# A change to a kernel

A Trainium2 kernel in raw Bass. Each change is traced through the code before it is run; then its result is given, and at the end why.

## The inputs

From the reference program:

~~~python
D_MODEL = 2048
BATCH = 1
SEQ = 512
DEPTH = 1
DEC_BATCH = 8
DEC_SEQ = 1
PAST_LEN = 512
PAGE_SIZE = 128
ATTN_HEADS = 8
ATTN_HEAD_DIM = 128
IDX_HEADS = 16
IDX_HEAD_DIM = 64
TOPK_MAX = 256
Q_BLOCK = 128
RET_HEADS = 8
RET_DK = 128
RET_DV = 128
RET_CHUNK = 128
ROPE_BASE = 10000.0
D_FF = 4 * D_MODEL
EPS = 1e-6
MIX_WIDTH = ATTN_HEADS * ATTN_HEAD_DIM + RET_HEADS * RET_DV
PROJ_SPLITS = (ATTN_HEADS * ATTN_HEAD_DIM, ATTN_HEAD_DIM, ATTN_HEAD_DIM,
               IDX_HEADS * IDX_HEAD_DIM, IDX_HEAD_DIM, IDX_HEADS,
               RET_HEADS * RET_DK, RET_HEADS * RET_DK, RET_HEADS * RET_DV, RET_HEADS * RET_DV)
PROJ_WIDTH = sum(PROJ_SPLITS)
kernel_name = 'dsa_retention_parallel_hybrid_step'
_drawn_inputs = setup_inputs
def setup_inputs(seed: int = 0) -> dict:
    key = jax.random.key(seed)
    ks = jax.random.split(key, 17)
    n_pages = PAST_LEN // PAGE_SIZE
    used = DEC_BATCH * n_pages
    n_pool = used + max(1, used // 4)
    f32 = jnp.float32
    gamma = 1.0 - jnp.exp2(-5.0 - jnp.arange(RET_HEADS, dtype=f32))
    ret_std = jnp.sqrt(1.0 / (1.0 - gamma ** 2)) * (RET_DK ** -0.5)
    page_table = jax.random.permutation(ks[6], n_pool)[:used].reshape(DEC_BATCH, n_pages).astype(jnp.int32)
    return {
        'x_prompt': jax.random.normal(ks[0], (BATCH, SEQ, D_MODEL), f32),
        'x_sample': jax.random.normal(ks[1], (DEC_BATCH, DEC_SEQ, D_MODEL), f32),
        'cache_k': jax.random.normal(ks[2], (n_pool, PAGE_SIZE, ATTN_HEAD_DIM), f32),
        'cache_v': jax.random.normal(ks[3], (n_pool, PAGE_SIZE, ATTN_HEAD_DIM), f32),
        'cache_idx_k': jax.random.normal(ks[4], (n_pool, PAGE_SIZE, IDX_HEAD_DIM), f32),
        'state_ret': jax.random.normal(ks[5], (DEC_BATCH, RET_HEADS, RET_DK, RET_DV), f32) * ret_std[None, :, None, None],
        'page_table': page_table,
        'norm1_g': 1.0 + 0.02 * jax.random.normal(ks[7], (D_MODEL,), f32),
        'w_in': jax.random.normal(ks[8], (D_MODEL, PROJ_WIDTH), f32) * (D_MODEL ** -0.5),
        'idx_k_norm_g': 1.0 + 0.02 * jax.random.normal(ks[9], (IDX_HEAD_DIM,), f32),
        'idx_k_norm_b': 0.02 * jax.random.normal(ks[10], (IDX_HEAD_DIM,), f32),
        'w_out': jax.random.normal(ks[11], (MIX_WIDTH, D_MODEL), f32) * (MIX_WIDTH ** -0.5),
        'norm2_g': 1.0 + 0.02 * jax.random.normal(ks[12], (D_MODEL,), f32),
        'w_up': jax.random.normal(ks[13], (D_MODEL, D_FF), f32) * (D_MODEL ** -0.5),
        'w_down': jax.random.normal(ks[14], (D_FF, D_MODEL), f32) * (D_FF ** -0.5),
        'final_norm_g': 1.0 + 0.02 * jax.random.normal(ks[15], (D_MODEL,), f32),
    }
def setup_inputs(seed=0):
    import zlib
    import numpy as np
    out = dict(_drawn_inputs(seed))
    spreads = {}
    factors = {'norm2_g': 3.364, 'final_norm_g': 2.733}
    for name, (base, spread) in spreads.items():
        noise = np.random.default_rng([zlib.crc32(name.encode()), seed]).standard_normal(out[name].shape)
        drawn = base * np.exp(spread * noise) if base else spread * noise
        out[name] = __import__('jax').numpy.asarray(drawn.astype(out[name].dtype))
    for name, factor in factors.items():
        out[name] = (out[name] * factor).astype(out[name].dtype)
    return out
~~~

## The kernel

This version passes the check below. Parts that the changes do not touch are left out, as marked.

~~~python
from contextlib import ExitStack, contextmanager
import concourse.bass as bass
from concourse import mybir
P = 128
D = 2048
KT = D // P
NP_, NS = 512, 8
T = NP_ + NS
HT = T // 2
QB = NP_ // P
NH = 8
IH, ID = 16, 64
TOPK = 128
PAGES = 4
CL = PAGES * P
CW = CL + 2
# ... lines 17 to 19 left out
EPS = 1e-6
MASKED = -1e30
TAKEN = -3.0e38
OFF_QA, OFF_KA, OFF_VA, OFF_QI = 0, 1024, 1152, 1280
OFF_KI, OFF_QR, OFF_KR, OFF_VR, OFF_GR = 2304, 2384, 3408, 4432, 5456
KIWI = ID + IH
RING = 4
TILE_QI, TILE_QA, TILE_VA, TILE_HEAD, TILE_OUT, TILE_MLP = 2, 10, 18, 19, 51, 67
TAKEN0 = 2
UNITS = 2 * TILE_MLP + NCHUNK * (2 * CH + KT)
LAST_TILE, LAST_UNIT = TILE_MLP + 24 * (NCHUNK - 1), UNITS - 2 * CH - KT
# ... lines 31 to 36 left out
def unit_of(tile):
    return 2 * tile
class Chain:
    def __init__(self, eng, sem):
        self.eng, self.sem, self.n, self.at = eng, sem, 0, 0
    def __call__(self, ins):
# ... lines 43 to 48 stand in the diff
        with self.eng.Fori(0, count) as i:
            self.at, self.n = at + i * per, n
            yield i
            assert self.n - n == per, f"{self.n - n} steps in a round, not {per}"
        self.at, self.n = at, n + count * per
def build(nc, x_prompt, x_sample, cache_k, cache_v, cache_idx_k, state_ret, page_table, norm1_g, w_in,
          idx_k_norm_g, idx_k_norm_b, w_out, norm2_g, w_up, w_down, final_norm_g, shapes_const, rotary, decay,
          y_p, y_s, k_p, v_p, ik_p, rs_p, k_s, v_s, ik_s, rs_s):
    ctx = ExitStack()
    with ctx:
        BASE = 16512
        def at(name, offset, shape, dt=F32):
            return nc.alloc_sbuf_tensor_at(name, shape, dt, offset=BASE + offset)
        def sem(name):
            return ctx.enter_context(nc.semaphore(name))
        a_hi = at("a_hi", 0, [P, KT, T], F32R)
# ... lines 65 to 72 left out
        x_in = at("x_in", M0, [P, QB, D])
        kpages = at("kpages", M0, [P, NS * PAGES, P])
        vpages = at("vpages", M0 + 16640, [P, NS * PAGES, P])
        R0 = 140800
        xr = at("xr", R0, [P, KT, T])
        qi = at("qi", R0, [P, 8, T])
        qa = at("qa", R0 + 16640, [P, NH, T])
        ipages = at("ipages", R0 + 16640, [P, NS * PAGES, ID])
# ... lines 81 to 99 left out
        for name, shape, dt, nbytes in (
                ("const", [P, 368], F32, 1472), ("ones", [P, P], F32, 512), ("gcol", [P, 48], F32, 192),
                ("rb", [P, T], F32, 2080), ("kt", [P, T], F32, 2080), ("vtok", [P, QB, P], F32, 2048),
                ("vs", [NS, P], F32, 512), ("kit", [P, T], F32, 2080), ("wi", [P, 5, IH], F32, 320),
                ("am", [P, QB - 1, NP_], BF16, 3072), ("st", [P, 96], F32, 384), ("pt_i", [1, 32], I32, 128)):
# ... lines 105 to 108 left out
        const, ones, gcol, rb, kt, vtok, vs, kit, wi, am, st, pt_i = small.values()
        assert o <= 188960
        kit_o = at("kit_o", 174080 + AM_OFFSET, [P, NP_])
        cs = at("cs", 188960, [P, 2, T])
        H0 = 193120
        xs_in = at("xs_in", H0, [NS, D])
        graw = at("graw", H0 + 8192, [48, P])
        lng = at("lng", H0 + 8704, [P, 2, ID])
        rdiag = at("rdiag", H0 + 11296, [P, 5, P])
# ... lines 118 to 120 left out
        kiwi = at("kiwi", H0 + 11296, [KIWI, T])
# ... lines 122 to 124 left out
        score = at("score", H0, [P, QB - 1, NP_])
        score_s = at("score_s", H0 + 6144, [NS, CW])
# ... lines 127 to 150 left out
        ident, cmask = const[:, 0:P], const[:, P:2 * P]
        zeta, gamma = const[:, 256:288].rearrange("p (k h) -> p k h", h=NH), const[:, 288:296]
        expand, fold = const[0:NS, 296:360], const[0:64, 360:368]
        g1, g2, gf = gcol[:, 0:16], gcol[:, 16:32], gcol[:, 32:48]
        G = ctx.enter_context(nc.psum_tensor("product", [P, 4, 512], F32))
        B = ctx.enter_context(nc.psum_tensor("banks", [P, 4, 512], F32))
        def pair(p, rows=P):
            return G[0:rows, 2 * p:2 * p + 2, 0:HT]
        def halves(x):
            return x.rearrange("p (a b) -> p a b", a=2)
        def one(i):
            return bass.ds(i, 1)
        def row(x, i):
            return x[:, one(i), :].rearrange("p o n -> p (o n)")
        QOFF = [0, 128, 384, 768]
        KOFF = [0, 512, 896, 1152]
        xt_dram = nc.dram_tensor("x_transposed", (P, KT * T), F32).ap()
        s_raw = [sem(f"weights_loaded_{u}") for u in range(2)]
# ... lines 169 to 179 stand in the diff
        (s_pi, s_pk, s_pv, s_qis, s_st, s_sk, s_ss, s_sr, s_sw, s_scs, s_ams, s_qam, s_at, s_ak, s_aq, s_ax,
         s_nms, s_exps, s_ps, s_dg, s_apt, s_so) = (
            sem(n) for n in (
                "ipages_loaded", "kpages_loaded", "vpages_loaded", "sample_iq", "ipages_turned", "sample_ik",
                "sample_dots", "sample_relu", "sample_weighed", "sample_scores", "sample_mask", "sample_q",
                "kpages_turned", "sample_k", "sample_qk", "mask_spread", "sample_max", "sample_exp", "sample_p",
                "own_diag", "sample_p_turned", "sample_o"))
        (s_qc, s_swap, s_rq, s_rk, s_xp, s_xd, s_nm, s_exp, s_pn, s_dh, s_rs, s_rst, s_rso, s_rv, s_vbd, s_sq,
         s_th, s_hs, s_head) = (
            sem(n) for n in (
# ... lines 190 to 193 left out
        (s_t1h, s_t1p, s_t1, s_xb, s_n2, s_n2m, s_n2v, s_n2s, s_rb2, s_t2h, s_t2, s_b, s_nf, s_nfm, s_nfv, s_nfs, s_yt,
         s_yx, s_ye, s_out, s_rn, s_chain) = (
            sem(n) for n in (
# ... lines 197 to 199 left out
        s_fin = [sem("rows_scaled_vector"), sem("rows_scaled_scalar")]
        block = ctx.enter_context(nc.Block())
        @block.sync
        def _(sp):
            def load_unit(slot, n, src, cols=P):
                if not isinstance(n, int) or n >= 2:
                    sp.wait_ge(s_lo, n - 1)
# ... lines 207 to 235 stand in the diff
            load_unit(0, unit_of(TILE_VA), rows(w_in, 0, OFF_VA))
            load_unit(1, unit_of(TILE_VA) + 1, rows(w_in, 1, OFF_VA))
            with sp.Fori(0, NH) as i:
                for u in range(8):
                    off = (OFF_VR, OFF_QR, OFF_KR, OFF_GR)[u // 2]
                    load_unit(u % 2, unit_of(TILE_HEAD) + 8 * i + u, rows(w_in, u % 2, off + P * i))
                    if u == 4:
                        sp.wait_ge(s_head, i + 1)
                        sp.dma_start(dh[:, :], decay[one(i), :, :].rearrange("a p n -> (a p) n")).then_inc(s_dh, 16)
                        sp.wait_ge(s_rso, 16 * i + 16)
                        sp.dma_start(rs[:, :, :], state_ret[:, one(i), :, :].rearrange("b a d e -> d (b a) e")
                                     ).then_inc(s_rs, 16)
            with sp.Fori(0, KT // 2) as i:
# ... lines 249 to 259 left out
            sp.wait_ge(s_kvo, 64)
            sp.wait_ge(s_rst, 16 * NH + 16)
            sp.wait_ge(s_rso, 16 * NH + 16)
            for n, (s, count, tb, half) in enumerate(PIECES):
                sp.wait_ge(s_fin[s], count)
                cols = slice(half * D // 2, (half + 1) * D // 2)
                sp.dma_start(y_p[0, tb * P:(tb + 1) * P, cols], out_t[:, tb, cols]).then_inc(s_out, 16)
            sp.wait_ge(s_fin[1], ACT_PIECES + 1)
            sp.dma_start(y_s.rearrange("b o d -> (b o) d"), out_s[:, :]).then_inc(s_out, 16)
            sp.wait_ge(s_out, 16 * (2 * QB + 1))
        @block.gpsimd
        def _(pool):
# ... lines 272 to 278 left out
            def low_units(first, last):
                with pool.Fori(0, (last - first) // RING) as i:
                    for u in range(RING):
                        slot, raw = (first + u) % RING, u % 2
                        pool.wait_ge(s_hi, first + 4 * i + u + 1)
                        pool.wait_ge(s_raw[raw], 16 * (2 * i + (first + u) // 2 + 1))
# ... lines 285 to 293 left out
        def _(pe):
            def unit(n, slot, hi, lo, out, first, last, k0=0, cols=P, ready=None, ready_at=0):
                pe.wait_ge(s_lo, n + 1)
                for k in range(8):
                    if ready is not None:
                        if ready is s_t1:
                            pe.wait_ge(*((s_t1p, k0 + k + 1) if k0 + k < NH else (s_t1, k0 + k + 1 - NH)))
                        else:
                            pe.wait_ge(ready, ready_at + k0 + k + 1)
                    for part, (w, a) in enumerate(((w_hi, hi), (w_hi, lo), (w_lo, hi))):
                        for half in range(2):
                            last_mm = nc.tensor.matmul(
                                out[:, half, :], w[:, slot, k, 0:cols], a[:, k0 + k, half * HT:(half + 1) * HT],
                                start=(first and k == 0 and part == 0), stop=(last and k == 7 and part == 2))
                return last_mm
            def tile(m, m_static, n, base_unit, cols=P, ready=None, between=None):
                out = pair(m_static % 2)[0:cols]
                if m_static >= 2:
                    pe.wait_ge(s_evac, m - 1)
                a = unit(n, base_unit % RING, a_hi, a_lo, out, True, False, 0, cols, ready)
                a.then_inc(s_used, 1)
                if between:
                    between()
                b = unit(n + 1, (base_unit + 1) % RING, a_hi, a_lo, out, False, True, 8, cols, ready)
                b.then_inc(s_used, 1)
            def turn(out, x, n):
                return nc.tensor.transpose(out, x, ident[0:n, 0:n])
# ... lines 321 to 345 stand in the diff
                    last = turn(B[:, b, tb * rows_:(tb + 1) * rows_], src[:, tb * P:(tb + 1) * P], rows_)
                last.then_inc(s_y, 1)
                turn(B[0:NS, b + 1, 0:rows_], src[:, NP_:T], rows_).then_inc(s_y, 1)
            def turn_kiwi():
                pe.wait_ge(s_rbd, 1)
                turn_tokens(1, kiwi, KIWI, 1, 0)
            def turn_index_keys():
                pe.wait_ge(s_ln, 1)
                pe.wait_ge(s_yd, 4)
                for tb in range(QB):
                    last = turn(B[:, 0, tb * P:(tb + 1) * P], ki_dup[:, tb, :], P)
                last.then_inc(s_kit, 1)
                turn(B[:, 1, 0:NS], ki_dup[0:NS, 4, :], NS)
# ... lines 359 to 367 stand in the diff
                         unit_of(TILE_QI + 2 + u))
            qi_tile(6)
# ... lines 370 to 377 stand in the diff
                        pe.wait_ge(s_evac, TILE_QA)
                    mm(B[:, j % 4, 0:P * (b + 1)], qi[:, h // 2, b * P:(b + 1) * P],
                       (kit, kit_o)[h % 2][:, 0:P * (b + 1)]).then_inc(s_is, 1)
                    j += 1
            pe.wait_ge(s_pi, 16 * NS * PAGES)
            pe.wait_ge(s_qis, 1)
            for step in range(NS + 2):
                if step < NS:
                    if step >= 2:
                        pe.wait_ge(s_sk, step - 1)
                    for g in range(0, PAGES, 2):
                        last = turn(G[:, step % 2, g // 2 * P:(g // 2 + 1) * P],
                                    ipages[:, PAGES * step + g:PAGES * step + g + 2, :].rearrange("p a d -> p (a d)"), P)
# ... lines 391 to 406 left out
            pe.wait_ge(s_pk, 16 * NS * PAGES)
# ... lines 408 to 429 left out
            def turn_sample_probs():
# ... lines 431 to 435 left out
                mm(B[0:NS, 1, 0:64], fold, diag_s[:, :]).then_inc(s_apt, 1)
            tile(TILE_VA, TILE_VA, unit_of(TILE_VA), unit_of(TILE_VA), between=turn_sample_probs)
            pe.wait_ge(s_xd, TAKEN0)
            pe.wait_ge(s_pv, 16 * NS * PAGES)
# ... lines 440 to 445 left out
            mm(B[:, 1, 0:64], vs[:, :], pown_s[:, :]).then_inc(s_so, 1)
            with pe.Fori(0, NH) as i:
# ... lines 448 to 454 left out
                def values_and_scores():
# ... lines 456 to 461 left out
                    turn(B[0:NS, fill(1), 0:P], rv[:, NP_:T], P).then_inc(s_xp, 1)
# ... lines 463 to 466 left out
                def output_and_decay():
# ... lines 468 to 481 left out
                    turn(B[0:NS, fill(16), 0:P], rk[:, NP_:T], P).then_inc(s_xp, 1)
# ... lines 483 to 494 left out
                for j in range(2):
                    x = fill(17 + j)
                    pe.wait_ge(s_xd, e0 + TAKEN0 + 17)
                    mm(B[:, x, :], ks_tok[:, :], vbd[:, 4 * j:4 * j + 4, :]).then_inc(s_xp, 1)
# ... lines 499 to 512 left out
                for n, cols in enumerate((slice(0, NP_), slice(NP_, T))):
                    pe.wait_ge(s_sq, 2 * i + 1 + n)
                    mm(B[:, fill(22 + n), 0:cols.stop - cols.start], ones[:, :], rv[:, cols]).then_inc(s_xp, 1)
# ... lines 516 to 519 left out
            pe.wait_ge(s_n2, KT + 1)
# ... lines 521 to 527 left out
            def down(m0, n0, ready_at, t, u):
                pe.wait_ge(s_evac, m0 + CH + t - 1)
                unit(n0 + 16 + t, (unit_of(TILE_MLP) + u) % RING, b_hi, b_lo, pair((TILE_MLP + u) % 2), True, True,
                     ready=s_b, ready_at=ready_at).then_inc(s_used, 1)
            def turn_rows(f):
# ... lines 533 to 538 left out
                turn(B[0:NS, b + 1, 0:P], yt[:, f % 2, NP_:T], P).then_inc(s_yx, 1)
# ... lines 540 to 557 left out
            turn_rows(KT - 1)
        @block.scalar
        def _(act):
            def high(n, slot, raw, cols=P, first=False):
                act.wait_ge(s_raw[raw], 16 * (n // 2 + 1) if isinstance(n, int) else n)
                if not first:
                    act.wait_ge(s_used, n - 3)
                nc.scalar.copy(w_hi[:, slot, :, 0:cols], w_raw[:, raw, :, 0:cols]).then_inc(s_hi, 1)
            def high_at(base, four_i, u):
                act.wait_ge(s_raw[u % 2], 8 * four_i + 16 * ((base + u) // 2 + 1))
                act.wait_ge(s_used, four_i + base + u - 3)
# ... lines 569 to 606 stand in the diff
            act.wait_ge(s_lnv, 1)
            act_fn(st[:, 10:15], st[:, 5:10], ACT.Sqrt).then_inc(s_lns, 1)
            act.wait_ge(s_ln, 1)
            act.dma_start(ik_p[0].rearrange("(k p) d -> p k d", p=P), ki_dup[:, 0:QB, 0:ID]).then_inc(s_rst, 16)
# ... lines 611 to 620 stand in the diff
                    act_fn(relu_p[:, j % 2, 0:P * (b + 1)], B[:, j % 4, 0:P * (b + 1)], ACT.Relu).then_inc(s_rl, 1)
                    j += 1
            act.wait_ge(s_ss, NS)
# ... lines 624 to 632 stand in the diff
                    act.wait_ge(s_aq, b - 1)
                nc.scalar.copy(kt_b[:, b % 2, 0:CL], B[:, b % 2, :])
                nc.scalar.copy(kt_b[:, b % 2, CL:CL + 1], kt[:, NP_ + b:NP_ + b + 1]).then_inc(s_ak, 1)
            act.wait_ge(s_nms, 1)
            act_fn(p_s[:, :], p_s[:, :], ACT.Exp, bias=st[0:64, 42:43], accum_out=st[0:64, 43:44]).then_inc(s_exps, 1)
            for u in range(2):
                high(unit_of(TILE_HEAD) + 2 + u, (unit_of(TILE_HEAD) + 2 + u) % RING, u)
# ... lines 640 to 642 left out
            with act.Fori(0, NH) as i:
                base, i8 = unit_of(TILE_HEAD) + 4, 8 * i
# ... lines 645 to 652 left out
                for b in range(QB):
                    act.wait_ge(s_nm, 4 * i + b + 1)
                    n = slice(QOFF[b], QOFF[b] + P * (b + 1))
                    act_fn(p_h[:, n], p_h[:, n], ACT.Exp, bias=st[:, 25 + b:26 + b],
                           accum_out=st[:, 29 + b:30 + b]).then_inc(s_exp, 1)
# ... lines 658 to 668 left out
                act.wait_ge(s_evac, TILE_HEAD + 4 * i + 4)
                act_fn(t2[:, :], rg[:, :], ACT.Tanh, scale=0.5).then_inc(s_th, 1)
                act.wait_ge(s_xd, 24 * i + TAKEN0 + 20)
                act_fn(rv[:, 0:NP_], ro[:, 0:NP_], ACT.Square).then_inc(s_sq, 1)
                act.wait_ge(s_xd, 24 * i + TAKEN0 + 22)
                act_fn(rv[:, NP_:T], ro[:, NP_:T], ACT.Square).then_inc(s_sq, 1)
                act.dma_start(rs_p[0, one(i), :, :].rearrange("a d e -> (a d) e"), rst[:, :]).then_inc(s_rst, 16)
                act.dma_start(rs_s[:, one(i), :, :].rearrange("b a d e -> d (b a) e"), rs[:, :, :]).then_inc(s_rso, 16)
                act.wait_ge(s_xd, 24 * i + TAKEN0 + 24)
                act_fn(rk[:, :], rv[:, :], ACT.Sqrt).then_inc(s_hs, 1)
            act.wait_ge(s_used, unit_of(TILE_OUT))
            for k in range(KT):
                if k == KT - 1:
                    act.wait_ge(s_head, NH + 1)
                nc.scalar.copy(a_hi[:, k, :], mix[:, k, :]).then_inc(s_t1h, 1)
            act.dma_start(xr[:, :, :].rearrange("p k t -> p (k t)"), xt_dram).then_inc(s_xb, 16)
# ... lines 685 to 688 left out
            for k in range(KT):
                act_fn(a_hi[:, k, :], xr[:, k, :], ACT.Identity, scale=g2[:, k:k + 1]).then_inc(s_t2h, 1)
            act.wait_ge(s_n2v, 1)
            act_fn(ny[:, :], nv[:, :], ACT.Sqrt).then_inc(s_n2s, 1)
            first, last_down = unit_of(TILE_MLP) + 4, UNITS - KT
# ... lines 694 to 696 left out
            def rows_of(f):
# ... lines 698 to 700 left out
                nc.scalar.copy(out_s[:, f * P:(f + 1) * P], B[0:NS, b + 1, 0:P]).then_inc(s_ye, 1)
# ... lines 702 to 705 left out
            for f in range(KT - 5, KT):
                if f == KT - 1:
                    act.wait_ge(s_nfv, 1)
                    act_fn(st[:, 75:80], st[:, 70:75], ACT.Sqrt).then_inc(s_nfs, 1)
                rows_of(f)
            act.wait_ge(s_rn, 1)
            act.wait_ge(s_ye, KT)
            for s, _, tb, half in PIECES:
                if s == 1:
                    x = out_t[:, tb, half * D // 2:(half + 1) * D // 2]
                    act_fn(x, x, ACT.Identity, scale=st[:, 75 + tb:76 + tb]).then_inc(s_fin[1], 1)
            act_fn(out_s[:, :], out_s[:, :], ACT.Identity, scale=st[0:NS, 79:80]).then_inc(s_fin[1], 1)
        @block.vector
        def _(dve):
            v = nc.vector
            step = Chain(dve, s_chain)
            def newton(y, var, t):
                step(v.reciprocal(y, y))
                step(v.tensor_tensor(t, var, y, ALU.mult))
                step(v.tensor_tensor(t, t, y, ALU.mult))
                step(v.tensor_scalar(t, t, -0.5, 1.5, ALU.mult, ALU.add))
# ... lines 727 to 742 stand in the diff
            for tb in range(5):
                last = v.tensor_scalar(rdiag[:, tb, :], ident, st[:, 10 + tb:11 + tb], None, ALU.mult)
            last.then_inc(s_diag, 1)
            dve.wait_ge(s_rbm, 1)
# ... lines 747 to 764 stand in the diff
            dve.wait_ge(s_y, 4)
            v.tensor_copy(ki5[0:NS, 4, :], B[0:NS, 1, 0:KIWI]).then_inc(s_yd, 1)
            dve.wait_ge(s_yd, 4)
            dve.wait_ge(s_lng, 32)
            ki, mu, var, y5, t5 = ki5[:, :, 0:ID], st[:, 20:25], st[:, 5:10], st[:, 10:15], st[:, 15:20]
            def spread(x):
                return x.unsqueeze(2).to_broadcast([P, 5, ID])
            def per_column(x):
                return x.unsqueeze(1).to_broadcast([P, 5, ID])
            wscale = IH ** -0.5 * ID ** -0.5
            step(v.tensor_scalar(wi[:, :, :], ki5[:, :, ID:KIWI], wscale, None, ALU.mult))
            step(v.tensor_tensor(zw[:, :, :], wi[0:NS, 4, :].unsqueeze(1).to_broadcast([NS, NS, IH]),
                                 ident[0:NS, 0:NS].unsqueeze(2).to_broadcast([NS, NS, IH]), ALU.mult))
# ... lines 778 to 782 left out
            step(v.tensor_scalar(var, var, 1.0 / ID, EPS, ALU.mult, ALU.add))
# ... lines 784 to 788 left out
            step(v.tensor_tensor(xc[:, :, :], xc[:, :, :], per_column(lng[:, 0, :]), ALU.mult))
            dve.wait_ge(s_spill, 16)
            v.tensor_tensor(ki_dup[:, :, 0:ID], xc[:, :, :], per_column(lng[:, 1, :]), ALU.add)
            v.tensor_tensor(ki_dup[:, :, ID:2 * ID], xc[:, :, :], per_column(lng[:, 1, :]), ALU.add).then_inc(s_ln, 1)
            dve.wait_ge(s_ln, 1)
            v.memset(kit[ID:P, :], 0.0)
            v.memset(kit_o[0:ID, :], 0.0)
# ... lines 796 to 805 stand in the diff
                    scaled(halves(row(qi, t)), TILE_QI + t, (TILE_QI + u) % 2)
            qi_taken(6)
            dve.wait_ge(s_kit, 2)
            v.tensor_copy(kit[0:ID, 0:NP_], B[0:ID, 0, :])
            v.tensor_copy(kit_o[ID:P, :], B[ID:P, 0, :]).then_inc(s_kitd, 1)
            v.tensor_copy(wis[:, :], B[:, 1, NS:2 * NS])
            v.tensor_copy(kit[0:ID, NP_:T], B[0:ID, 1, 0:NS]).then_inc(s_kitd, 1)
            qi_taken(7)
            dve.wait_ge(s_evac, TILE_QA)
            q4 = qis[:, :].rearrange("p (b x) -> p b x", x=144)[:, :, 0:IH].rearrange("p b (t two) -> p t b two", two=2)
            for rows_ in (slice(0, ID), slice(ID, P)):
                v.tensor_copy(q4[rows_, :, :, 0], qi[0:ID, :, NP_:T])
                last = v.tensor_copy(q4[rows_, :, :, 1], qi[ID:P, :, NP_:T])
# ... lines 819 to 841 stand in the diff
                    dve.wait_ge(s_ss, b - 1)
# ... lines 843 to 848 stand in the diff
            v.tensor_copy(score_s[:, CL:CL + 1], B[0:NS, 0, 256:257])
            for half in range(2):
                last = v.tensor_copy(score_s[:, 0:CL].rearrange("b (j two n) -> b two j n", two=2, n=P)[:, half],
                                     B[0:NS, half, 0:256].rearrange("b (j n) -> b j n", n=P))
            last.then_inc(s_scs, 1)
            dve.wait_ge(s_scs, 1)
# ... lines 855 to 873 stand in the diff
            v.tensor_copy(qam[:, :].rearrange("p (b x) -> p b x", x=72)[:, :, 0:NH],
                          qa[:, :, NP_:T].rearrange("p h b -> p b h")).then_inc(s_qam, 1)
            v.tensor_scalar(score_s[:, :], score_s[:, :], TAKEN, MASKED, ALU.not_equal, ALU.mult).then_inc(s_ams, 1)
            for b in range(1, QB):
                n = P * (b + 1)
                last = v.tensor_scalar(am[:, b - 1, 0:n], score[:, b - 1, 0:n], TAKEN, MASKED, ALU.not_equal, ALU.mult)
            step(last)
            scale = P ** -0.5
            dve.wait_ge(s_ax, 1)
            step(v.tensor_copy(halves(am_s[:, :]), G[0:64, 2:4, 0:257]))
            dve.wait_ge(s_aq, NS)
            step(v.scalar_tensor_tensor(out=halves(p_s[:, :]), in0=B[0:64, 2:4, 0:257], scalar=scale,
                                        in1=halves(am_s[:, :]), op0=ALU.mult, op1=ALU.add))
            v.tensor_reduce(st[0:64, 42:43], p_s[:, :], X, ALU.max, negate=True).then_inc(s_nms, 1)
            dve.wait_ge(s_exps, 1)
            step(v.reciprocal(st[0:64, 44:45], st[0:64, 43:44]))
            v.tensor_scalar(p_s[:, :], p_s[:, :], st[0:64, 44:45], None, ALU.mult).then_inc(s_ps, 1)
# ... lines 891 to 904 left out
            v.tensor_tensor(mix[:, 0:NH, NP_:T], o_own, mix[:, 0:NH, NP_:T], ALU.add).then_inc(s_head, 1)
            with step.loop(NH, 12) as i:
# ... lines 907 to 910 left out
                def rotate(out, m, p, s_out, nth, c):
                    dve.wait_ge(s_used, 2 * m + 2)
                    dve.wait_ge(s_swap, 2 * i + nth)
# ... lines 914 to 918 left out
                    v.tensor_tensor(out, out, t2[:, :], ALU.add).then_inc(s_out, 1)
# ... lines 920 to 925 left out
                for b in range(QB):
                    n = slice(QOFF[b], QOFF[b] + P * (b + 1))
                    x = full(2 + b)
                    v.scalar_tensor_tensor(out=p_h[:, n], in0=B[:, x, 0:P * (b + 1)], scalar=scale,
                                           in1=cmask if b == 0 else am[:, b - 1, 0:P * (b + 1)],
                                           op0=ALU.mult, op1=ALU.add).then_inc(s_xd, 1)
                    dve.wait_ge(s_xd, e0 + TAKEN0 + b + 3)
                    v.tensor_reduce(st[:, 25 + b:26 + b], p_h[:, n], X, ALU.max, negate=True).then_inc(s_nm, 1)
# ... lines 934 to 951 left out
                v.tensor_tensor(ktok[:, :, :], B[:, full(15), :].rearrange("p (k d) -> p k d", d=P),
                                st[:, 37:41].unsqueeze(2).to_broadcast([P, QB, P]), ALU.mult).then_inc(s_xd, 1)
                v.tensor_copy(ks_tok[:, :], B[0:NS, full(16), 0:P]).then_inc(s_xd, 1)
                v.tensor_tensor(vbd[:, :, :], vs_tok[:, :].unsqueeze(1).to_broadcast([NS, NS, P]),
                                ident[0:NS, 0:NS].unsqueeze(2).to_broadcast([NS, NS, P]), ALU.mult).then_inc(s_vbd, 1)
                scaled(halves(rg[:, :]), m0 + 3, (TILE_HEAD + 1) % 2)
                dve.wait_ge(s_rs, 16 * i + 16)
                for j in range(2):
                    r4 = rs[:, 4 * j:4 * j + 4, :]
                    v.scalar_tensor_tensor(out=r4, in0=r4, scalar=st[:, 41:42],
                                           in1=B[:, full(17 + j), :].rearrange("p (b e) -> p b e", e=P),
                                           op0=ALU.mult, op1=ALU.add).then_inc(s_xd, 1)
# ... lines 964 to 966 left out
                for n, cols in enumerate((slice(0, NP_), slice(NP_, T))):
                    v.tensor_scalar(rv[:, cols], B[:, full(22 + n), 0:cols.stop - cols.start], 1.0 / P, EPS,
                                    ALU.mult, ALU.add).then_inc(s_xd, 1)
# ... lines 970 to 983 left out
            with step.loop(KT // 2, 2) as i:
                for u in range(2):
# ... lines 986 to 989 left out
                    v.tensor_tensor(halves(xt), pair((TILE_OUT + u) % 2), halves(xt), ALU.add).then_inc(s_evac, 1)
# ... lines 991 to 993 left out
                    v.tensor_tensor(ssum[:, :], ssum[:, :], sq[:, :], ALU.add).then_inc(s_n2, 1)
            def inverse_rms(s_m, s_v, s_s, between=None):
                dve.wait_ge(s_m, 1)
                v.tensor_scalar(halves(nv[:, :]), B[:, 0:2, 0:HT], 1.0 / D, EPS, ALU.mult, ALU.add).then_inc(s_v, 1)
# ... lines 998 to 1009 left out
            def hidden(m0, n0):
                with step.loop(CH // 2, 4) as i:
                    for u in range(2):
                        t = 2 * i + u
                        dve.wait_ge(s_used, n0 + 4 * i + 2 * u + 2)
                        v.scalar_tensor_tensor(out=halves(u1[:, :]), in0=pair((TILE_MLP + u) % 2), scalar=0.0,
                                               in1=halves(rb[:, :]), op0=ALU.max, op1=ALU.mult).then_inc(s_evac, 1)
# ... lines 1017 to 1021 left out
            def add_down(n0, t, u, xt):
                dve.wait_ge(s_used, n0 + 16 + t + 1)
                v.tensor_tensor(halves(xt), pair((TILE_MLP + u) % 2), halves(xt), ALU.add).then_inc(s_evac, 1)
# ... lines 1025 to 1050 left out
            v.tensor_scalar(st[0:NS, 74:75], G[0:NS, 2, 4:5], 1.0 / D, EPS, ALU.mult, ALU.add).then_inc(s_nfv, 1)
            dve.wait_ge(s_nfs, 1)
            newton(st[:, 75:80], st[:, 70:75], st[:, 80:85])
            v.tensor_copy(st[:, 85:86], st[:, 75:76]).then_inc(s_rn, 1)
            dve.wait_ge(s_ye, KT)
            for s, _, tb, half in PIECES:
                if s == 0:
                    x = out_t[:, tb, half * D // 2:(half + 1) * D // 2]
                    v.tensor_scalar(x, x, st[:, 75 + tb:76 + tb], None, ALU.mult).then_inc(s_fin[0], 1)
# ... lines 1060 to 1063 left out
def shape_constants():
# ... lines 1065 to 1067 left out
    const = np.zeros((P, 368), np.float32)
# ... lines 1069 to 1081 left out
    rotary = np.stack([np.concatenate([cos, cos]), np.concatenate([-sin, sin])], axis=1).astype(np.float32)
# ... lines 1083 to 1095 left out
        args.append(nc.dram_tensor(name, a.shape, _mybir.dt.from_np(a.dtype), kind="ExternalInput").ap())
    for i, shape in enumerate(_OUTS):
# ... lines 1098 to 1101 left out
~~~

## The check

Each version is built for the chip and then run in the instruction-level simulator with its race detector on. The run must end, and the outputs must be finite and agree with the reference within bounds. A version can fail by a data race, a semaphore race, a deadlock, NaN or inf, wrong values, a read of memory that it has not written, or a refusal by the build. The simulator fills memory that was never written with NaN and refuses most reads of bytes that still belong to an earlier tile. The race detector takes semaphore waits and drains, with what follows from them, as order. Queue order serves between TensorE's matmuls and transposes, except in the row-tile case below; on another engine it does not order a compute instruction's write after an earlier compute instruction's read, whatever the distance. It also counts as data races, when nothing orders them, two engines on one PSUM bank and 32-partition quadrant, reads included; two matmuls from different row tiles of one tiling mode into one bank and quadrant; and two Pool instructions in which different Q7 cores both read or both write the same 16 partitions, the cores being counted from each operand's start partition. A wait on an engine's compute instruction covers its earlier compute instructions. Most reads of SBUF or PSUM bytes last written under another tensor's name are refused, padding included.

## Change 1, to the kernel above

~~~diff
--- before.py
+++ after.py
@@ -43,6 +43,12 @@
         ins.then_inc(self.sem, 1)
         self.n += 1
         self.eng.wait_ge(self.sem, self.at + self.n)
+    def mark(self, ins):
+        ins.then_inc(self.sem, 1)
+        self.n += 1
+        return self.n
+    def wait(self, n):
+        self.eng.wait_ge(self.sem, self.at + n)
     @contextmanager
     def loop(self, count, per):
         at, n = self.at, self.n
@@ -169,11 +175,11 @@
         s_hi, s_lo, s_used = sem("weights_hi"), sem("weights_lo"), sem("weights_used")
         s_evac = sem("tile_taken")
         s_x = [sem(f"x_loaded_{u}") for u in range(5)]
-        (s_cst, s_rot, s_gr, s_lng, s_pt, s_set, s_ssq, s_gt, s_gc, s_xt, s_xr, s_a0, s_spill, s_var, s_sqrt,
+        (s_cst, s_rot, s_gr, s_lng, s_pt, s_set, s_ssq, s_gt, s_gc, s_xt, s_xr, s_a0h, s_a0, s_spill, s_var, s_sqrt,
          s_diag, s_rbm, s_rbd, s_y, s_yd, s_kvo, s_lnv, s_lns, s_ln, s_kit, s_kitd, s_is, s_rl, s_ic) = (
             sem(n) for n in (
                 "consts_loaded", "rotary_loaded", "gains_loaded", "ln_loaded", "pages_listed", "set_up",
-                "squares_summed", "gains_turned", "gains_ready", "x_turned", "xr_ready", "a0_ready", "x_spilled",
+                "squares_summed", "gains_turned", "gains_ready", "x_turned", "xr_ready", "a0_hi", "a0_ready", "x_spilled",
                 "var_ready", "sqrt_ready", "diag_ready", "rms_spread", "rms_ready", "kv_turned", "kv_taken",
                 "kv_stored", "ln_var", "ln_sqrt", "ln_done", "kit_turned", "kit_ready",
                 "index_dots", "index_relu", "index_added"))
@@ -207,29 +213,36 @@
                 sp.dma_start(w_raw[:, slot, :, 0:cols], src.rearrange("(k p) c -> p k c", p=P)).then_inc(s_raw[slot], 16)
             def rows(w, half, col, cols=P):
                 return w[half * 1024:half * 1024 + 1024, bass.ds(col, cols)]
+            sp.dma_start(const[:, :], shapes_const).then_inc(s_cst, 16)
+            sp.dma_start(xs_in[:, :], x_sample.rearrange("b o d -> (b o) d")).then_inc(s_x[4], 16)
+            for tb in range(QB):
+                if tb == QB - 1:
+                    load_unit(0, 0, rows(w_in, 0, OFF_KA))
+                sp.dma_start(x_in[:, tb, :], x_prompt[0, tb * P:(tb + 1) * P, :]).then_inc(s_x[tb], 16)
+            load_unit(1, 1, rows(w_in, 1, OFF_KA))
             sp.dma_start(pt_i[:, :], page_table.rearrange("b j -> (b j)")[None, :]).then_inc(s_pt, 16)
-            for tb in range(QB):
-                sp.dma_start(x_in[:, tb, :], x_prompt[0, tb * P:(tb + 1) * P, :]).then_inc(s_x[tb], 16)
-            sp.dma_start(xs_in[:, :], x_sample.rearrange("b o d -> (b o) d")).then_inc(s_x[4], 16)
-            load_unit(0, 0, rows(w_in, 0, OFF_KA))
-            load_unit(1, 1, rows(w_in, 1, OFF_KA))
-            sp.wait_ge(s_xr, KT)
-            sp.dma_start(xt_dram, xr[:, :, :].rearrange("p k t -> p (k t)")).then_inc(s_spill, 16)
             load_unit(0, 2, rows(w_in, 0, OFF_KI, KIWI), KIWI)
             load_unit(1, 3, rows(w_in, 1, OFF_KI, KIWI), KIWI)
             sp.wait_ge(s_pt, 16)
+            def qi_unit(i, u):
+                load_unit(u % 2, unit_of(TILE_QI) + 4 * i + u, rows(w_in, u % 2, OFF_QI + 256 * i + P * (u // 2)))
+            def load_pages(j):
+                page = sp.value_load(pt_i[0:1, one(j)])
+                for dst, cache, s in ((ipages, cache_idx_k, s_pi), (kpages, cache_k, s_pk), (vpages, cache_v, s_pv)):
+                    sp.dma_start(dst[:, one(j), :], cache[one(page), :, :].rearrange("a p d -> p a d")).then_inc(s, 16)
+            qi_unit(0, 0)
+            qi_unit(0, 1)
             sp.wait_ge(s_spill, 16)
             sp.wait_ge(s_a0, KT)
-            with sp.Fori(0, 4) as i:
+            qi_unit(0, 2)
+            qi_unit(0, 3)
+            with sp.Fori(1, 4) as i:
                 for u in range(4):
-                    load_unit(u % 2, unit_of(TILE_QI) + 4 * i + u, rows(w_in, u % 2, OFF_QI + 256 * i + P * (u // 2)))
-                    for v in range(2):
-                        j = 8 * i + 2 * u + v
-                        page = sp.value_load(pt_i[0:1, one(j)])
-                        for dst, cache, s in ((ipages, cache_idx_k, s_pi), (kpages, cache_k, s_pk),
-                                              (vpages, cache_v, s_pv)):
-                            sp.dma_start(dst[:, one(j), :], cache[one(page), :, :].rearrange("a p d -> p a d")
-                                         ).then_inc(s, 16)
+                    qi_unit(i, u)
+                    for v in range(3 if u < 2 else 2):
+                        load_pages(10 * i + (0, 3, 6, 8)[u] + v - 10)
+            for j in range(30, 32):
+                load_pages(j)
             with sp.Fori(0, 4) as i:
                 for u in range(4):
                     load_unit(u % 2, unit_of(TILE_QA) + 4 * i + u, rows(w_in, u % 2, OFF_QA + 256 * i + P * (u // 2)))
@@ -321,25 +334,26 @@
             def mm(out, lhsT, rhs, start=True, stop=True):
                 return nc.tensor.matmul(out, lhsT, rhs, start=start, stop=stop, skip_group_check=True)
             pe.wait_ge(s_cst, 16)
+            pe.wait_ge(s_x[4], 16)
+            for f in range(KT):
+                last = turn(G[:, 0, f * NS:(f + 1) * NS], xs_in[:, f * P:(f + 1) * P], NS)
+            last.then_inc(s_xt, 1)
             pe.wait_ge(s_gr, 48)
-            turn(B[:, 3, 0:48], graw[:, :], 48).then_inc(s_gt, 1)
-            for tb in range(5):
+            turn(G[:, 1, 0:48], graw[:, :], 48).then_inc(s_gt, 1)
+            for tb in range(QB):
                 pe.wait_ge(s_x[tb], 16)
-            for f in range(KT):
-                b = 2 * (f % 2)
-                if f == 1:
-                    pe.wait_ge(s_gc, 1)
-                if f >= 2:
-                    pe.wait_ge(s_xr, f - 1)
+                for q in range(4):
+                    if tb:
+                        pe.wait_ge(s_xr, 4 * tb + q - 2)
+                    for r in range(4):
+                        last = turn(B[:, q, r * P:(r + 1) * P], x_in[:, tb, (4 * q + r) * P:(4 * q + r + 1) * P], P)
+                    last.then_inc(s_xt, 1)
+            tile(0, 0, 0, 0, ready=s_a0)
+            def spread_rms():
+                pe.wait_ge(s_diag, 1)
                 for tb in range(QB):
-                    turn(B[:, b, tb * P:(tb + 1) * P], x_in[:, tb, f * P:(f + 1) * P], P)
-                turn(B[:, b + 1, 0:NS], xs_in[:, f * P:(f + 1) * P], NS).then_inc(s_xt, 1)
-            tile(0, 0, 0, 0, ready=s_a0)
-            pe.wait_ge(s_xr, KT)
-            pe.wait_ge(s_diag, 1)
-            for tb in range(QB):
-                mm(B[:, 0, tb * P:(tb + 1) * P], ones[:, :], rdiag[:, tb, :])
-            mm(B[:, 1, 0:NS], ones[0:NS, :], rdiag[0:NS, 4, 0:NS]).then_inc(s_rbm, 1)
+                    mm(B[:, 0, tb * P:(tb + 1) * P], ones[:, :], rdiag[:, tb, :])
+                mm(B[:, 1, 0:NS], ones[0:NS, :], rdiag[0:NS, 4, 0:NS]).then_inc(s_rbm, 1)
             def turn_tokens(nth, src, rows_, m, b):
                 pe.wait_ge(s_evac, m + 1)
                 for tb in range(QB):
@@ -359,9 +373,9 @@
                 turn(B[:, 1, NS:2 * NS], zw[:, :, :].rearrange("b c h -> b (c h)"), NS).then_inc(s_kit, 1)
             def qi_tile(t, **kw):
                 tile(TILE_QI + t, TILE_QI + t, unit_of(TILE_QI + t), unit_of(TILE_QI + t), **kw)
-            tile(1, 1, 2, 2, KIWI, between=lambda: turn_tokens(0, kt, P, 0, 2))
-            qi_tile(0, between=turn_kiwi)
-            qi_tile(1)
+            tile(1, 1, 2, 2, KIWI, between=spread_rms)
+            qi_tile(0, between=lambda: turn_tokens(0, kt, P, 0, 2))
+            qi_tile(1, between=turn_kiwi)
             with pe.Fori(0, 2) as i:
                 for u in range(2):
                     tile(TILE_QI + 2 + 2 * i + u, TILE_QI + 2 + u, unit_of(TILE_QI + 2) + 4 * i + 2 * u,
@@ -370,8 +384,8 @@
             qi_tile(7, between=turn_index_keys)
             pe.wait_ge(s_kitd, 2)
             j = 0
-            for b in range(1, QB):
-                for h in range(IH):
+            for h in range(IH):
+                for b in range(1, QB):
                     if j >= 4:
                         pe.wait_ge(s_rl, j - 3)
                     if b == 1 and h == IH - 2:
@@ -569,38 +583,36 @@
                 nc.scalar.copy(w_hi[:, (base + u) % RING, :, :], w_raw[:, u % 2, :, :]).then_inc(s_hi, 1)
             def act_fn(out, in_, fn, **kw):
                 return nc.scalar.activation(out, in_, fn, **kw)
-            act.dma_start(const[:, :], shapes_const).then_inc(s_cst, 16)
             for n, g in enumerate((norm1_g, norm2_g, final_norm_g)):
                 act.dma_start(graw[16 * n:16 * n + 16, :], g.rearrange("(k p) -> k p", p=P)).then_inc(s_gr, 16)
-            act.dma_start(cs[:, :, :], rotary).then_inc(s_rot, 16)
-            for n, g in enumerate((idx_k_norm_g, idx_k_norm_b)):
-                act.dma_start(lng[:, n, :], g[None, :].to_broadcast([P, ID])).then_inc(s_lng, 16)
             act.wait_ge(s_set, 1)
-            for tb in range(5):
+            for nth, tb in enumerate((4, 0, 1, 2, 3)):
                 act.wait_ge(s_x[tb], 16)
-                if tb:
-                    act.wait_ge(s_ssq, tb)
-                if tb < QB:
-                    sqs = act_fn(G[:, :, :].rearrange("p a b -> p (a b)"), x_in[:, tb, :], ACT.Square,
-                                 accum_out=st[:, tb:tb + 1])
-                else:
-                    sqs = act_fn(G[0:NS, :, :].rearrange("p a b -> p (a b)"), xs_in[:, :], ACT.Square,
-                                 accum_out=st[0:NS, 4:5])
-                sqs.then_inc(s_ssq, 1)
+                n = NS if tb == 4 else P
+                for half in range(2):
+                    if nth or half:
+                        act.wait_ge(s_ssq, 2 * nth + half)
+                    x = (xs_in[:, :] if tb == 4 else x_in[:, tb, :])[:, half * 1024:(half + 1) * 1024]
+                    act_fn(G[0:n, 2:4, :].rearrange("p a b -> p (a b)"), x, ACT.Square,
+                           accum_out=st[0:n, 5 * half + tb:5 * half + tb + 1]).then_inc(s_ssq, 1)
+                if tb == 2:
+                    high(0, 0, 0, first=True)
+            act.wait_ge(s_gc, 1)
             for f in range(KT):
-                if f == 8:
-                    high(0, 0, 0, first=True)
+                if f == 4:
                     high(1, 1, 1, first=True)
-                b = 2 * (f % 2)
-                act.wait_ge(s_xt, f + 1)
-                nc.scalar.copy(xr[:, f, 0:NP_], B[:, b, :])
-                nc.scalar.copy(xr[:, f, NP_:T], B[:, b + 1, 0:NS]).then_inc(s_xr, 1)
+                act.wait_ge(s_xr, 4 * (QB - 1) + f // 4 + 2)
+                act_fn(a_hi[:, f, :], xr[:, f, :], ACT.Identity, scale=g1[:, f:f + 1]).then_inc(s_a0h, 1)
+            act.dma_start(xt_dram, xr[:, :, :].rearrange("p k t -> p (k t)")).then_inc(s_spill, 16)
             high(2, 2, 0, KIWI, first=True)
             high(3, 3, 1, KIWI, first=True)
             act.wait_ge(s_var, 1)
             act_fn(st[:, 10:15], st[:, 5:10], ACT.Sqrt).then_inc(s_sqrt, 1)
-            high(4, 0, 0)
-            high(5, 1, 1)
+            act.dma_start(cs[:, :, :], rotary).then_inc(s_rot, 16)
+            for n, g in enumerate((idx_k_norm_g, idx_k_norm_b)):
+                act.dma_start(lng[:, n, :], g[None, :].to_broadcast([P, ID])).then_inc(s_lng, 16)
+            for n in range(4, 8):
+                high(n, n % RING, n % 2)
             act.wait_ge(s_yd, 2)
             act.dma_start(k_p[0].rearrange("(k p) d -> p k d", p=P), kout[:, :, :]).then_inc(s_kvo, 16)
             act.dma_start(k_s.rearrange("b o d -> (b o) d"), kout_s[:, :]).then_inc(s_kvo, 16)
@@ -611,10 +623,10 @@
             act.dma_start(ik_s.rearrange("b o d -> (b o) d"), ki_dup[0:NS, 4, 0:ID]).then_inc(s_rso, 16)
             with act.Fori(0, 4) as i:
                 for u in range(4):
-                    high_at(unit_of(TILE_QI) + 2, 4 * i, u)
+                    high_at(unit_of(TILE_QI) + 4, 4 * i, u)
             j = 0
-            for b in range(1, QB):
-                for h in range(IH):
+            for h in range(IH):
+                for b in range(1, QB):
                     act.wait_ge(s_is, j + 1)
                     if j >= 2:
                         act.wait_ge(s_ic, j - 1)
@@ -624,9 +636,7 @@
             act_fn(relu_s[:, :, :], G[:, 2:4, 0:257], ACT.Relu).then_inc(s_sr, 1)
             with act.Fori(0, 4) as i:
                 for u in range(4):
-                    high_at(unit_of(TILE_QA) + 2, 4 * i, u)
-            for u in range(2):
-                high(unit_of(TILE_HEAD) + u, (unit_of(TILE_HEAD) + u) % RING, u)
+                    high_at(unit_of(TILE_QA) + 4, 4 * i, u)
             for b in range(NS):
                 act.wait_ge(s_at, b + 1)
                 if b >= 2:
@@ -727,16 +737,23 @@
                 step(v.tensor_tensor(y, y, t, ALU.mult))
             step(v.memset(ones[:, :], 1.0))
             v.memset(st[:, :], 1.0).then_inc(s_set, 1)
+            dve.wait_ge(s_xt, 1)
+            v.tensor_copy(xr[:, :, NP_:T], G[:, 0, 0:KT * NS].rearrange("p (f n) -> p f n", n=NS)).then_inc(s_xr, 1)
             dve.wait_ge(s_gt, 1)
-            v.tensor_copy(gcol[:, :], B[:, 3, 0:48]).then_inc(s_gc, 1)
+            v.tensor_copy(gcol[:, :], G[:, 1, 0:48]).then_inc(s_gc, 1)
+            for tb in range(QB):
+                for q in range(4):
+                    dve.wait_ge(s_xt, 4 * tb + q + 2)
+                    v.tensor_copy(xr[:, 4 * q:4 * q + 4, tb * P:(tb + 1) * P],
+                                  B[:, q, :].rearrange("p (f n) -> p f n", n=P)).then_inc(s_xr, 1)
             dve.wait_ge(s_gc, 1)
             for f in range(KT):
-                dve.wait_ge(s_xr, f + 1)
-                step(v.tensor_scalar(a_hi[:, f, :], xr[:, f, :], g1[:, f:f + 1], None, ALU.mult))
+                dve.wait_ge(s_a0h, f + 1)
                 v.scalar_tensor_tensor(out=a_lo[:, f, :], in0=xr[:, f, :], scalar=g1[:, f:f + 1],
                                        in1=a_hi[:, f, :].bitcast(F32), op0=ALU.mult, op1=ALU.subtract).then_inc(s_a0, 1)
-            dve.wait_ge(s_ssq, 5)
-            v.tensor_scalar(st[:, 5:10], st[:, 0:5], 1.0 / D, EPS, ALU.mult, ALU.add).then_inc(s_var, 1)
+            dve.wait_ge(s_ssq, 10)
+            step(v.tensor_tensor(st[:, 5:10], st[:, 0:5], st[:, 5:10], ALU.add))
+            v.tensor_scalar(st[:, 5:10], st[:, 5:10], 1.0 / D, EPS, ALU.mult, ALU.add).then_inc(s_var, 1)
             dve.wait_ge(s_sqrt, 1)
             newton(st[:, 10:15], st[:, 5:10], st[:, 15:20])
             dve.wait_ge(s_cst, 16)
@@ -747,18 +764,19 @@
             v.tensor_copy(rb[:, 0:NP_], B[:, 0, :])
             v.tensor_copy(rb[:, NP_:T], B[:, 1, 0:NS]).then_inc(s_rbd, 1)
             dve.wait_ge(s_rbd, 1)
-            dve.wait_ge(s_rot, 16)
-            for n in range(2):
-                step(v.tensor_tensor(cs[:, n, :], cs[:, n, :], rb[:, :], ALU.mult))
             def scaled(out, m, p, rows_=P):
                 dve.wait_ge(s_used, 2 * m + 2)
                 v.tensor_tensor(out, pair(p, rows_), halves(rb[0:rows_, :]), ALU.mult).then_inc(s_evac, 1)
             scaled(halves(kt[:, :]), 0, 0)
+            scaled(halves(kiwi[:, :]), 1, 1, KIWI)
             dve.wait_ge(s_y, 1)
             v.tensor_copy(kout[:, :, :], B[:, 2, :].rearrange("p (k d) -> p k d", d=P)).then_inc(s_yd, 1)
             dve.wait_ge(s_y, 2)
             v.tensor_copy(kout_s[:, :], B[0:NS, 3, 0:P]).then_inc(s_yd, 1)
-            scaled(halves(kiwi[:, :]), 1, 1, KIWI)
+            def qi_taken(t):
+                scaled(halves(qi[:, t, :]), TILE_QI + t, (TILE_QI + t) % 2)
+            dve.wait_ge(s_spill, 16)
+            qi_taken(0)
             step(v.memset(ki5[:, 4, :], 0.0))
             dve.wait_ge(s_y, 3)
             v.tensor_copy(ki5[:, 0:QB, :], B[:, 0, 0:QB * KIWI].rearrange("p (k d) -> p k d", d=KIWI)).then_inc(s_yd, 1)
@@ -796,10 +814,10 @@
             v.memset(qam[:, :], 0.0)
             v.memset(kis[:, :, :, :], 0.0)
             step(v.memset(qis[:, :], 0.0))
-            def qi_taken(t):
-                scaled(halves(qi[:, t, :]), TILE_QI + t, (TILE_QI + t) % 2)
-            qi_taken(0)
             qi_taken(1)
+            dve.wait_ge(s_rot, 16)
+            for n in range(2):
+                step(v.tensor_tensor(cs[:, n, :], cs[:, n, :], rb[:, :], ALU.mult))
             with dve.Fori(0, 2) as i:
                 for u in range(2):
                     t = 2 + 2 * i + u
@@ -819,23 +837,20 @@
             last.then_inc(s_qis, 1)
             dve.wait_ge(s_kvo, 32)
             j = 0
-            for b in range(1, QB):
-                n = P * (b + 1)
-                for h in range(IH):
+            for h in range(IH):
+                for b in range(1, QB):
+                    n = P * (b + 1)
                     dve.wait_ge(s_rl, j + 1)
                     if h == 0:
                         ins = v.tensor_scalar(score[:, b - 1, 0:n], relu_p[:, j % 2, 0:n], wi[:, b, h:h + 1], None,
                                               ALU.mult)
                     else:
-                        dve.wait_ge(s_ic, j)
+                        dve.wait_ge(s_ic, j - 2)
                         ins = v.scalar_tensor_tensor(out=score[:, b - 1, 0:n], in0=relu_p[:, j % 2, 0:n],
                                                      scalar=wi[:, b, h:h + 1], in1=score[:, b - 1, 0:n],
                                                      op0=ALU.mult, op1=ALU.add)
                     ins.then_inc(s_ic, 1)
                     j += 1
-                dve.wait_ge(s_ic, j)
-                diag = score[:, b - 1, b * P:(b + 1) * P]
-                step(v.tensor_tensor(diag, diag, cmask, ALU.add))
             for b in range(NS):
                 dve.wait_ge(s_st, b + 1)
                 if b >= 2:
@@ -843,6 +858,11 @@
                 v.tensor_copy(kis[0:ID, b % 2, 0, 0:256], G[0:ID, b % 2, 0:256])
                 v.tensor_copy(kis[ID:P, b % 2, 1, 0:256], G[ID:P, b % 2, 0:256])
                 v.tensor_copy(kis[0:ID, b % 2, 0, 256:257], kit[0:ID, NP_ + b:NP_ + b + 1]).then_inc(s_sk, 1)
+            dve.wait_ge(s_ic, j)
+            for b in range(1, QB):
+                diag = score[:, b - 1, b * P:(b + 1) * P]
+                last = v.tensor_tensor(diag, diag, cmask, ALU.add)
+            step(last)
             dve.wait_ge(s_sw, 1)
             v.memset(kt_b[:, :, CL + 1:CW], 0.0)
             v.memset(score_s[:, CL + 1:CW], MASKED)
@@ -855,19 +875,25 @@
             dve.wait_ge(s_rst, 16)
             dve.wait_ge(s_rso, 16)
             with step.loop(4, 4 * 4 * 2) as i:
-                def take(scores, n_rows):
-                    for _ in range(TOPK // 8 // 4):
-                        m8 = st[0:n_rows, 48:56]
-                        step(v.max(m8, scores))
-                        v.tensor_copy(st[:, 65:66], st[:, 64:65])
-                        step(v.match_replace(scores, m8, scores, TAKEN))
-                        v.tensor_copy(st[:, 65:66], st[:, 64:65])
+                def take(*blocks):
+                    at0 = None
+                    for r in range(TOPK // 8 // 4 * 2):
+                        for n, scores in enumerate(blocks):
+                            m8 = st[0:scores.shape[0], (48, 56)[n]:(48, 56)[n] + 8]
+                            if r:
+                                step.wait(at0 + n)
+                                v.tensor_copy(st[:, 65 + n:66 + n], st[:, 64:65])
+                            at = step.mark(v.match_replace(scores, m8, scores, TAKEN) if r % 2 else v.max(m8, scores))
+                            if n == 0:
+                                first = at
+                        at0 = first
+                    step.wait(at)
+                    v.tensor_copy(st[:, 66:67], st[:, 64:65])
                 for u in range(2):
-                    take(score[:, 2 * u, 0:256 * (u + 1)], P)
                     if u == 0:
-                        take(score[:, 1, 0:3 * P], P)
+                        take(score[:, 0, 0:2 * P], score[:, 1, 0:3 * P])
                     else:
-                        take(score_s[:, :], NS)
+                        take(score[:, 2, :], score_s[:, :])
                     t = 2 * i + u
                     scaled(halves(row(qa, t)), TILE_QA + t, (TILE_QA + u) % 2)
             dve.wait_ge(s_evac, TILE_VA)
~~~

### Trace

1. Hunks in order.
- `Chain` gains `mark` and `wait`.
- A semaphore `s_a0h` is added.
- SP loads are reordered: const, xs_in, x_in, units 0 to 3, pages. The spill moves to ACT.
- PE transposes xs_in into G bank 0, gains into G bank 1, x into B banks 0-3. `spread_rms` and the token turns move one tile later.
- The score loops on PE, ACT and DVE become h outer, b inner.
- ACT squares in halves into G banks 2-3, writes `a_hi`, and covers units 4-7, 8-23 and 24-39.
- DVE evacuates x, sums the halves, and moves `kiwi`, `qi_taken(0)`, `cs` and the diagonal.
- `take` interleaves two blocks.

2. Names. The tuple order `s_xr, s_a0h, s_a0` matches "xr_ready", "a0_hi", "a0_ready". One more semaphore is small against the 256 on the core, of which some are reserved.

3. Transposes of x. `s_xt` is 1 after the samples, then 4tb+q+2 after each group, and DVE waits for exactly that. The `s_xr` values are the same numbers. Can PE overwrite B bank q before DVE has read it? At tb=1, q=0 it waits for 2, the evacuation of (0,0); at tb=3, q=3 it waits for 13, the evacuation of (2,3). The formula `4 * tb + q - 2` is right on every trip. Sample columns fill 16*8=128 of G bank 0; gains use G bank 1. ACT is on different banks from PE and DVE here.

4. `a_hi` on ACT. f=0 waits for 14, the evacuation of (3,0); f=15 waits for 17, the last. `s_gc` is waited for first. The same form, `act_fn(a_hi[:, k, :], xr[:, k, :], ACT.Identity, scale=g2...)`, already exists, so the operand is legal. DVE reads `a_hi` after `s_a0h` f+1. Its read of its own `xr` writes is ordered through ACT's `s_xr` wait. PE tile 0 waits for `s_a0`, which brings all of that, and DVE's reads of G banks 0-1, before the write to pair 0.

5. Squares. `st[0:n, 5*half+tb]` gives columns 0-9. ACT waits for 2*nth+half, so each Square finishes before the next reuses G 2:4. Ten increments match `dve.wait_ge(s_ssq, 10)`. Rows 8-127 of columns 4 and 9 hold 1.0 from the memset, so their sum is finite and never NaN. Does tile 1 write G 2:4 too early? PE has passed `s_a0` of 16, after `s_a0h`, which ACT issues after the Squares.

6. Start-up cycle check. SP's unit 2 needs `s_lo` 1, which needs `high(0)` after the Square of x 2; x 3 is not involved. Unit 3 needs lo of unit 1, reached at f==4. Unit 4 needs lo of unit 2, after the `a_hi` loop. Unit 6 needs lo of unit 4; `high(4)` needs `s_used` 1 from tile 0 and the `s_var` chain on DVE, which needs only `s_a0` work and `s_ssq`. `high(6)` and `high(7)` need `s_used` 3 and 4, that is tile 1, whose `spread_rms` needs `s_diag` and thus `s_sqrt`, issued on ACT before `high(4)`. No cycle.

7. Spill and overlays. The removed SP wait for `s_xr` is replaced by ACT's wait for 17. Pages overwrite x_in and the upper part of xr only after SP's `s_spill` and `s_a0` waits, which stand before the first `load_pages`. `qi_taken(0)` writes the lower part of xr: DVE waits for `s_spill`, and `s_used` 6 carries PE's `s_a0` wait, ordering DVE's own earlier reads of xr.

8. Pages. Loop i=1 gives offsets 0-2, 3-5, 6-7, 8-9; i=2 gives 10-19; i=3 gives 20-29; then 30 and 31. All 32 come once. Twelve `value_load` calls stand where there were eight; register limits are not stated.

9. Moved turns. `spread_rms` writes B 0-1 after DVE's x evacuations, covered by `s_diag`. `kiwi` shares its offset with `rdiag`; PE's reads of `rdiag` end at `s_rbm`, which DVE waits for. `qi_tile(0)` needs `s_evac` 1 (kt), `qi_tile(1)` needs 2 (kiwi), and DVE evacuates kt, kiwi, qi 0 in that order. `turn_kiwi` waits for `s_rbd` before rewriting B 0-1. DVE's `qi_taken(0)` needs units 4 and 5, whose high copies stand before ACT's `s_yd` wait. The `kout` offset is left out; formerly `kiwi` was written after `kout` with its store unawaited, so those two are disjoint.

10. `cs` and `lng` are loaded later on ACT, and their waits `s_rot` and `s_lng` still precede their readers. The `cs` scaling now follows `qi_taken(1)`, long before `rotate`.

11. High units. 4-7 straight, then `high_at(8)` over 16 units to 23, then `high_at(24)` to 39, then the existing 40 and 41. Units 22-23, now before the relus, need `s_used` 19 and 20, which `qi_tile(7)` gives; SP's raw loads of them need only earlier low copies. No dependence on the relus.

12. Scores. Three blocks per h, so the previous write of one block is j-3, complete at `s_ic` j-2, as waited. Bank j%4 is protected by `s_rl` j-3 and `relu_p` by `s_ic` j-1. The wait for tile qi 7 at b==1, h==14 precedes its first reader, since b=1 is first in each h. The diagonal adds follow `s_ic` 48 and end in `step(last)`.

13. `take`. 8 rounds times 2 blocks times 2 calls give 32, equal to `4 * 4 * 2`, so the assert holds. At r=1, n=1 the wait is for `at0 + 1`, the max of block 1. At r=2 it covers the match_replace that read the same `m8`. r=0 needs no wait because the previous call ended in `step.wait(at)`. Copies to columns 65 and 66 are separated by those waits as well: each precedes a mark that is awaited before the next. Columns 56-63 are new scratch; no printed line uses them elsewhere. Over four trips each block gets 16 rounds of 8, 128 as before.

14. Weighing. No printed line fails. The riskiest new access is the write of `qi[:, 0, :]` over xr, closed by `dve.wait_ge(s_spill, 16)` together with the `s_used` wait in `scaled`. What remains is register use on SP and hidden aliases. The forecast is a pass.

Verdict before the run: it passes the check (chance of passing: 84 in 100).

### Result

The version passed the check.

## Why change 1 passed

A near version failed with a data race:

~~~text
RaceCondition: Single-core race (core 0)
WRITE(st_91) without proper synchronization with prior op WRITE(st_91) which is DVE instruction #181, but this WRITE is only synchronized with DVE instructions through #180.
Prior Instruction I-6347 : DVE TensorCopy wait:S[vector_step]>=R[DVE_tmp_6344] out=[dt.float32@st_91_set+65:[[96, 128], [1, 1]]] in=[dt.float32@st_91_set+64:[[96, 128], [1, 1]]] 
Current Instruction I-6352 : DVE TensorCopy wait:S[vector_step]>=R[DVE_tmp_6349] out=[dt.float32@st_91_set+65:[[96, 128], [1, 1]]] in=[dt.float32@st_91_set+64:[[96, 128], [1, 1]]] 
~~~

From that version to this one:

~~~diff
--- before.py
+++ after.py
@@ -883,5 +883,5 @@
                             if r:
                                 step.wait(at0 + n)
-                                v.tensor_copy(st[:, 65:66], st[:, 64:65])
+                                v.tensor_copy(st[:, 65 + n:66 + n], st[:, 64:65])
                             at = step.mark(v.match_replace(scores, m8, scores, TAKEN) if r % 2 else v.max(m8, scores))
                             if n == 0:
@@ -889,5 +889,5 @@
                         at0 = first
                     step.wait(at)
-                    v.tensor_copy(st[:, 65:66], st[:, 64:65])
+                    v.tensor_copy(st[:, 66:67], st[:, 64:65])
                 for u in range(2):
                     if u == 0:
~~~

The easiest place to break is the scratch copy inside `take`. With two interleaved blocks, `step.wait(at0 + n)` waits only for the same block's previous mark, and the other block's copy comes later in the queue than that mark.

In the near version both copies wrote column 65. At r=1 the order is max 0, max 1, copy, match_replace 0, copy. The second copy waits for max 1, which does not cover the first copy. This fits the message: the prior write is #181, synchronized only through #180. The message does not name r, so r=1 is likely.

`st[:, 65 + n:66 + n]` gives each block its own column. Each copy then stands before its own block's mark, and the next copy to that column waits for that mark or a later one. After the loop, `step.wait(at)` covers the last copy to column 66 before the closing copy. The next call's copy to 66 waits for its own max 1, issued after that closing copy. By these waits the closing copy would be ordered on column 65 too (not run).

The rule comes from the message: two unsynchronized DVE writes to the same bytes count as a race, queue order notwithstanding. The Trainium skill's VectorE page reports stale same-engine reads after writes without a semaphore; it does not measure this write pair.

On a chip. No chip run of this version is shown, and a pass in the simulator leaves that open.

The trace in hindsight. The forecast was right. Step 13 decided it: "each precedes a mark that is awaited before the next" is the true reason for columns 65 and 66, though stated without running the copies by trip. Recounting gives 8 rounds times 2 blocks times 2 calls, 32. Step 14 named the write of `qi[:, 0, :]` over xr as riskiest; the near version shows that the copies in `take` were a real risk. Step 9 rested on the left-out `kout` offset, inferred from the earlier order. The pass settles, for the build and simulator, step 8's doubt over twelve `value_load` calls and step 14's over hidden aliases.

To carry over. When two wait chains are interleaved on VectorE so that each waits only for its own earlier mark, check that no scratch column is written by both: a wait for one chain's mark does not cover the other chain's later write.
